# A change to a kernel

A Trainium2 kernel in raw Bass. Each change is traced through the code before it is run; then its result is given, and at the end why.

## The inputs

From the reference program:

~~~python
D_MODEL = 1024
BATCH = 1
SEQ = 256
DEPTH = 1
PLE_DIM = 256
EPS = 1e-6
ROPE_THETA = 10000.0
MOBA_HEADS = 8
MOBA_HEAD_DIM = 64
MOBA_BLOCK = 256
MOBA_TOPK = 3
MOBA_Q_CHUNK = 16
MOBA_WIDTH = MOBA_HEADS * MOBA_HEAD_DIM
MLA_HEADS = 8
MLA_Q_LORA = 256
MLA_KV_LORA = 128
MLA_NOPE_DIM = 64
MLA_ROPE_DIM = 32
MLA_V_DIM = 64
MLA_QK_DIM = MLA_NOPE_DIM + MLA_ROPE_DIM
MLA_WIDTH = MLA_HEADS * MLA_V_DIM
MLA_Q_BLOCK = 128
N_EXPERTS = 32
TOP_K = 4
D_EXPERT = 1024
SWIGLU_LIMIT = 7.0
SWIGLU_ALPHA = 1.702
EXPERT_ROW_BLOCK = 128
IN_SPLITS = (MOBA_WIDTH, MOBA_WIDTH, MOBA_WIDTH, MLA_Q_LORA, MLA_KV_LORA, MLA_ROPE_DIM, D_MODEL, D_MODEL)
D_IN = 3 * MOBA_WIDTH + MLA_Q_LORA + MLA_KV_LORA + MLA_ROPE_DIM + 2 * D_MODEL
CHUNK = 64
N_MEM = 256
MEM_HEADS = 4
MEM_HEAD_DIM = D_MODEL // MEM_HEADS
MIX_WIDTH = D_MODEL
HG_WIDTH = MIX_WIDTH // 2
HG_HEADS = 4
HG_HEAD_DIM = HG_WIDTH // HG_HEADS
SB_WIDTH = MIX_WIDTH - HG_WIDTH
SB_HEADS = 8
SB_BLOCK = 128
D_FF = 2816
def setup_inputs(seed=0):
    out = dict(first_inputs(seed))
    for name, value in second_inputs(seed + 1).items():
        if name != "x":
            out[name + "_2"] = value
    return out
def setup_inputs(seed=0):
    import zlib
    import numpy as np
    out = dict(_drawn_inputs(seed))
    spreads = {}
    factors = {'moba_q_norm': 3.197,
     'moba_k_norm': 4.007,
     'mla_q_lat_norm': 8.0,
     'mla_kv_lat_norm': 4.194,
     'mla_q_norm': 3.175,
     'mla_k_norm': 4.929,
     'b_gate_up': 8.0,
     'b_down': 8.0,
     'g_ple': 8.0,
     'ffn1_norm_2': 7.203,
     'mix_norm_2': 3.469,
     'hg_gnorm_2': 8.0,
     'sb_gnorm_2': 29.698,
     'mem_q_norm_2': 8.0,
     'mem_kv_norm_2': 8.0,
     'ffn2_norm_2': 22.838}
    for name, (base, spread) in spreads.items():
        noise = np.random.default_rng([zlib.crc32(name.encode()), seed]).standard_normal(out[name].shape)
        drawn = base * np.exp(spread * noise) if base else spread * noise
        out[name] = __import__('jax').numpy.asarray(drawn.astype(out[name].dtype))
    for name, factor in factors.items():
        out[name] = (out[name] * factor).astype(out[name].dtype)
    return out
~~~

## The kernel

This version passes the check below. Parts that the changes do not touch are left out, as marked.

~~~python
from contextlib import ExitStack
from typing import NamedTuple
import numpy as np
import concourse.bass as bass
from concourse import mybir
F32 = mybir.dt.float32
F32R = mybir.dt.float32r
BF16 = mybir.dt.bfloat16
I32 = mybir.dt.int32
ALU = mybir.AluOpType
ACT = mybir.ActivationFunctionType
AXX = mybir.AxisListType.X
S, D, EPS = 256, 1024, 1e-6
NE, DE, CAP = 32, 1024, 64
DFF = 2816
C_ID, C_CM, C_LT, C_NGE, C_ONE, C_IOTA, C_RC, C_RS, C_MC, C_MS, C_SEL, C_HM = (
# ... lines 17 to 28 left out
    for half, cc, cs in ((32, C_RC, C_RS), (16, C_MC, C_MS)):
# ... lines 30 to 64 left out
NS = 5
# ... lines 66 to 71 left out
class Plan:
    def __init__(self):
        self.parts, self.of = [], {}
# ... lines 75 to 108 left out
        for x, c0 in (("hv", 1024), ("hg", 1536)):
# ... lines 110 to 118 left out
    def add(self, key, parts, expert=-1, split=True):
        self.of[key] = [len(self.parts) + i for i in range(len(parts))]
        self.parts += [Part(name, expert, k0, k, c0, n, split) for name, k0, k, c0, n in parts]
    def ffn(self, f):
        for b in range(DFF // 256):
            for i, x in enumerate(("gate", "up")):
                self.add((f, x, b), [(f + "_w_gu_2", 0, 8, i * DFF + b * 256, 256)])
# ... lines 126 to 138 stand in the diff
    def __init__(self, name, sem, known):
        self.name, self.sem, self.known, self.new = name, sem, known, {}
        self.last = None
    def stage(self, name):
        self.at, self.n = self.sem(f"{self.name}_{name}_done"), 0
    def now(self, *keys):
        self.n += 1
        for k in keys:
            assert k not in self.new, k
            self.new[k] = (self.at, self.n)
        self.last = self.at, self.n
        return self.at, 1
    def __getitem__(self, key):
        if key in self.new:
            return self.new[key]
        if not self.known:
            return self.sem("unknown"), 1
        name, n = self.known[key]
        return self.sem(name), n
# ... lines 158 to 161 left out
def build(nc, d, out, known):
    plan = Plan()
    parts, of = plan.parts, plan.of
    with ExitStack() as ctx:
        named = {}
        def sem(name):
            if name not in named:
                named[name] = ctx.enter_context(nc.semaphore(name))
            return named[name]
# ... lines 171 to 191 left out
        PS = ctx.enter_context(nc.psum_tensor("PS", [128, 8, 512], F32))
# ... lines 193 to 200 left out
        def W(o, *shape):
            return view(Wt, o, shape)
# ... lines 203 to 214 left out
        def bc(ap, shape, *axes):
            for a in axes:
                ap = ap.unsqueeze(a)
            return ap.to_broadcast(shape)
        def rows(w, k0, nk, c0, n):
            return w[k0 * 128:(k0 + nk) * 128, c0:c0 + n].rearrange("(k p) n -> p k n", p=128)
        stat_at = [0]
        def stats(n):
            o = stat_at[0]
# ... lines 224 to 235 stand in the diff
            return held(ring_r, i, 0)
        def chunks(v, i):
            return v.rearrange("p (k n) -> p k n", k=parts[i].k)
        pe, act, dve, pool = (Count(n, sem, known.get(n)) for n in ("pe", "act", "dve", "pool"))
        def ready(i):
            if not parts[i].split:
                return loaded[plan.slot[i]], plan.load_n[i]
            return (dve if plan.on_vector(i) else pool)["lo", i]
        (x_in0, x_in1, id_in, colv_in, rowv_in, tables_in, hm_in, bgu_in, bd_in, wr_in, p_in, mem_in, final_in, out_done) = (
            sem(n + "_loaded") for n in ("x0", "x1", "ident", "colv", "rowv", "tables", "hm", "b_gu", "b_down",
                                         "w_router", "p", "mem", "final_norm", "out"))
# ... lines 247 to 252 stand in the diff
            return v[:, 0], v[:, 1], v
        xT = halves(xr)
        ident, lt, one, nge = C(C_ID, 128), C(C_LT, 128), C(C_ONE, 128), C(C_NGE, 128)
        xs = W(12096, 2, D)
# ... lines 257 to 287 left out
        hT32 = W(18240, 8, 256)
        hnl, hnh, rn = R32(0, 2, D), R32(2048, 2, D), ss_of["out"]
# ... lines 290 to 292 left out
        PW = [R32(9728 + 256 * i, 256) for i in range(2)]
        gm, sg, uc = W(10240, 512), W(10752, 512), W(11264, 512)
        hh = gm
        HT = W(11776, 4, 128)
# ... lines 297 to 299 left out
        bd, wr = Wt[0:32, BD:BD + 1024], W(WR, 8, 32)
# ... lines 301 to 303 left out
        coef, coefo, rm = (W(R0 + 208 + 64 * i, 2, 32) for i in range(3))
# ... lines 305 to 307 left out
        cT = Wt[0:32, R0 + 624:R0 + 880]
        cs = stats(2)
        BY, BG, BU, BDN, BM = 0, 4, 5, 6, 7
# ... lines 311 to 316 stand in the diff
        ob2 = [xr32[:, 2048 * i:2048 * i + 2048].rearrange("p (k m) -> p k m", k=2) for i in range(2)]
        oh = W(20288, 8, 256)
        ogm, osg, ouc = W(10240, 256), W(10752, 256), W(11264, 256)
        obr, obc, oco = Wt[0:16, 12288:12416], W(12416, 16), W(12432, 2)
        normed = W(0, 2, D)
# ... lines 322 to 325 left out
        hT = (R32(6144, 22, 256), R32(6144 + 5632, 22, 256))
# ... lines 327 to 337 left out
        mix_xT = (R32(12288, 8, 256), R32(14336, 8, 256))
# ... lines 339 to 374 left out
        oT = (R32(4096, 8, 256), R32(6144, 8, 256))
# ... lines 376 to 387 left out
        def tensor(e):
            def turn_pair(src, c0, m, bank, key):
                for c in range(m):
                    for h in range(2):
                        o = PS[:, bank, c * 256 + h * 128:c * 256 + h * 128 + 128]
                        t = e.transpose(o, src[:, h, (c0 + c) * 128:(c0 + c + 1) * 128], ident)
                t.then_inc(*pe.now(key))
            def tok(lT, of_w, h, o, key, chunk=None, nk=8):
                kper = nk // len(of_w)
                hs = slice(h * 128, (h + 1) * 128)
                for k in range(nk):
                    i, kk = of_w[k // kper], k % kper
                    if h == 0 and kk == 0:
                        e.wait_ge(*ready(i))
# ... lines 402 to 408 left out
            def tok_part(lT, of_w, part, h, o, key, waits=()):
                i, hs = of_w[part], slice(h * 128, (h + 1) * 128)
                nk = parts[i].k
                if h == 0 and i:
                    e.wait_ge(*ready(i))
                whi, wlo = chunks(hi(i), i), chunks(lo(i), i)
                for kk in range(nk):
                    k = part * nk + kk
                    if waits and kk % 2 == 0:
                        e.wait_ge(*waits[kk // 2])
                    if h == 0 and i == 0:
                        e.wait_ge(*dve["lo", 0, kk])
# ... lines 421 to 424 left out
                t.then_inc(*pe.now(*([key] if last else [(key, part)]), *([("w", i)] if h else [])))
            def feat(rT, i, bank, key, chunk=None):
                e.wait_ge(*ready(i))
# ... lines 428 to 437 left out
            def feat_halves(rT, i, bank, key, chunk=None):
                e.wait_ge(*ready(i))
# ... lines 440 to 450 left out
            def tok_both(lT, i, bank, key):
                e.wait_ge(*ready(i))
                whi, wlo = chunks(hi(i), i), chunks(lo(i), i)
                nk = parts[i].k
                for h in range(2):
                    hs, o = slice(h * 128, (h + 1) * 128), PS[:, bank, h * 256:(h + 1) * 256]
# ... lines 457 to 515 left out
            def turn_probs(a):
                for n in range(2):
                    e.wait_ge(*dve[a, "probs", n])
                for h in range(8):
# ... lines 520 to 523 left out
                    if h % 4 == 3:
                        t.then_inc(*pe.now((a, "turned", h // 4)))
# ... lines 526 to 592 left out
            for g in range(8):
# ... lines 594 to 598 left out
                for j in range(2):
                    hh_ = 2 * g + j
                    src = qb4 if hh_ < 8 else kb4
# ... lines 602 to 643 left out
            def logits(k):
                e.wait_ge(*(dve if k // 2 % 2 else act)["hT", k // 2, k % 2])
                for h in range(2):
# ... lines 647 to 654 stand in the diff
                    t = e.transpose(PS[:, 4 + c // 2, (c % 2) * 256 + h * 128:(c % 2) * 256 + h * 128 + 128],
# ... lines 656 to 667 stand in the diff
            for i in range(4):
                e.wait_ge(*(dve if i % 2 else act)["hT", i, 1])
            e.wait_ge(*act["bias_2", 64])
# ... lines 671 to 684 left out
            t.then_inc(*pe.now("rsb"))
# ... lines 686 to 694 left out
            def spread(n):
                g, i = n // 4, n % 4
                e.wait_ge(*pool["PGb", g])
                for h in range(2):
                    e.matmul(PS[:, BDN, h * 128:(h + 1) * 128], PGb[g % 2][:, h, i, :], identb[:, :], start=True, stop=True,
                             skip_group_check=True)
                for h in range(2):
# ... lines 702 to 736 stand in the diff
                if n not in MEM_T + MEM_KV + (P_T,) + PLE_PROJ:
                    return
# ... lines 739 to 757 left out
            def down(n):
                for kp in range(2):
# ... lines 760 to 767 stand in the diff
                                         stop=kp == 1 and kk == 3, skip_group_check=True)
                    t.then_inc(*pe.now(("w", w), *([("dn", n)] if kp == 1 else [])))
            def combine(n):
                e.wait_ge(*dve["YR", n])
                for half in (YRh, YRl):
# ... lines 773 to 778 left out
            def combine_last():
                n = NE - 1
                e.wait_ge(*dve["YR", n])
                for dh in range(2):
                    for h in range(2):
# ... lines 784 to 787 left out
                        t.then_inc(*pe.now(("y", h, dh)))
            def spilled(n):
# ... lines 790 to 792 left out
                e.transpose(PS[:, 5, 0:16], obr, ident[0:16, 0:16]).then_inc(o_pe, 1)
# ... lines 794 to 811 left out
            def crowded():
                e.wait_ge(*act["PW", CHECK])
                e.wait_ge(*act["HT", CHECK - 1])
                e.wait_ge(*dve["cs", CHECK])
                e.wait_ge(*dve["counts"])
                most = e.value_load(cnt[0:1, 32:33], min_val=0, max_val=S)
                with e.If(most > CAP):
                    with e.Fori(0, NE) as n:
                        m = e.value_load(cnt[0:1, bass.ds(n, 1)], min_val=0, max_val=S)
# ... lines 821 to 830 stand in the diff
                    crowded()
                gate_up(n)
                if n == 0:
# ... lines 834 to 841 stand in the diff
                    down(n - 1)
                if g + 1 < NE // 4:
                    e.wait_ge(*(dve["XG", (n - 1) // 4 + 1, (n - 1) % 4] if n else dve["cT"]))
                    if n in MEM_T + (P_T,):
                        e.wait_ge(*dve["beside", n])
# ... lines 847 to 877 stand in the diff
                             [dve["pleT", 2 * part + i] for i in range(2)] if h == 0 else ())
            def ple_last(part, h):
                tok_part(xT, of["ple_gate", 1], part, h, PS[:, 2 + h, :], ("ple", 1, h))
            for part, h in ((0, 0), (0, 1), (1, 0)):
                ple_last(part, h)
            def ffn(f, xT):
                for blk in range(1, 11):
                    for x in ("gate", "up"):
                        if blk == 1 and x == "up":
                            e.wait_ge(*dve[f + "N", 3])
                        if blk == 2 and x == "up":
                            e.wait_ge(*act[f, "silu", 0])
                            e.wait_ge(*dve[f, "hT", 0])
                        if blk > 2:
                            e.wait_ge(*(act[f, "silu", blk - 2] if x == "gate" else dve[f, "hT", blk - 2]))
                        feat_halves(xT, of[f, x, blk][0], ffn_bank(x, blk), (f, x, blk),
# ... lines 894 to 900 stand in the diff
                    for kk, h in ((0, 0), (0, 1), (1, 0), (1, 1)):
                        c, hs = 2 * kp + kk, slice(h * 128, (h + 1) * 128)
                        for q, (z, half) in enumerate(((0, hi(w)), (0, lo(w)), (1, hi(w)))):
                            for nb in range(2):
                                t = e.matmul(PS[:, 4 + 2 * h + nb, :], hT[z][:, c, hs],
                                             chunks(half, w)[:, kk, nb * 512:(nb + 1) * 512], start=c == 0 and q == 0,
# ... lines 907 to 922 stand in the diff
            into("ple", 4, "ffn1T", xT2, ffn_two("ffn1"), lambda: ple_last(1, 1), 2)
            pe.stage("ffn1")
            ffn("ffn1", xT)
            for nb, h in ((0, 0), (0, 1), (1, 0)):
                ffn_last("ffn1", h, nb)
            into("mix", 0, "mixT", mix_xT, [(of["qf", 2 + c][0], 4 + c, ("qf", 2 + c)) for c in range(2)],
# ... lines 929 to 940 left out
            def sb_a(g):
                l, m, z = sb_views(g)
                for a in range(2):
                    hs = slice(64 * a, 64 * a + 64)
# ... lines 945 to 1032 left out
            def out_product(kh, nb, h):
                w = of["out2", kh][nb]
                if h == 0:
                    e.wait_ge(*ready(w))
                hs, o = slice(h * 128, (h + 1) * 128), PS[:, 4 + 2 * nb + h, :]
# ... lines 1038 to 1106 left out
        def scalar(e):
# ... lines 1108 to 1115 left out
            def turned(dst, i, bank, name, from_t, key):
                e.wait_ge(*pe[from_t])
                for c in range(2):
                    t = e.activation(dst[0][:, 2 * i + c, :], PS[:, bank, c * 256:(c + 1) * 256], ACT.Identity,
                                     scale=gain(name, 2 * i + c))
                    t.then_inc(*act.now((key, i, c)))
# ... lines 1122 to 1287 left out
            def spread(n):
                if n > 1:
                    e.wait_ge(*pe["comb", n - 2])
                e.wait_ge(*dve["cs", n])
                e.copy(PW[n % 2], PS[:, BDN, 0:256]).then_inc(*act.now(("PW", n)))
# ... lines 1293 to 1624 left out
        def vector(e):
# ... lines 1626 to 1632 left out
                        e.tensor_tensor(lo(j), raw(j), hi(j).bitcast(F32), ALU.subtract).then_inc(*dve.now(("lo", j)))
            def turned(dst, i, bank, name, key):
                e.wait_ge(*act[key, i, 1])
                for c in range(2):
                    t = e.scalar_tensor_tensor(out=dst[1][:, 2 * i + c, :], in0=PS[:, bank, c * 256:(c + 1) * 256],
                                               scalar=gain(name, 2 * i + c), in1=dst[0][:, 2 * i + c, :].bitcast(F32),
                                               op0=ALU.mult, op1=ALU.subtract)
                t.then_inc(*dve.now((key, i)))
# ... lines 1641 to 1697 left out
            def probs(a, n):
                c0, p = (0, P1) if n else (8, P0)
# ... lines 1700 to 1755 left out
            for i, m in ((0, 2), (1, 1)):
                e.wait_ge(*pe["lat_t", i])
                e.tensor_tensor(latT[:, 2 * i:2 * i + m, :], PS[:, 4 + i, 0:m * 256].rearrange("p (c t) -> p c t", c=m),
                                bc(gain("mla_q_lat_norm", 2 * i, m), [128, m, 256], 2), ALU.mult).then_inc(*dve.now(("latT", i)))
# ... lines 1760 to 1771 left out
            e.tensor_copy(kb4[:, :, :, 64:96], bc(cc[:, :, 384:416], [128, 2, 8, 32], 2)).then_inc(*dve.now("k_pe"))
# ... lines 1773 to 1789 left out
            def row_gain(v, n):
                e.tensor_tensor(v, v, bc(R("mla_" + n + "_norm", 96), [128, 16, 96], 1), ALU.mult).then_inc(*dve.now(n + "b_gain"))
# ... lines 1792 to 1796 left out
            e.tensor_tensor(kb, kb, bc(ss_k, [128, 16, 96], 2), ALU.mult).then_inc(*dve.now("kb_n"))
# ... lines 1798 to 1823 left out
            for g in range(2):
                e.wait_ge(*pe["mla", "turned", g])
# ... lines 1826 to 1848 left out
            def residual(name, h, nb, bank, key, scale=None):
                e.wait_ge(*pe[key])
                o = x[:, h, nb * 512:(nb + 1) * 512]
                if scale is None:
                    t = e.tensor_tensor(o, PS[:, bank, :], o, ALU.add)
                else:
                    t = e.scalar_tensor_tensor(out=o, in0=PS[:, bank, :], scalar=scale, in1=o, op0=ALU.mult, op1=ALU.add)
                t.then_inc(*dve.now(("x_" + name, h, nb)))
            lo_to(24)
            for p0, key in ((0, "bias_1"), (64, "bias_2")):
                e.wait_ge(*act["bias_1", 64] if p0 else act["bias_hi"])
                e.tensor_tensor(bgu[p0:96, :], bgu[p0:96, :], bgub[p0:96, :], ALU.subtract).then_inc(*dve.now((key, "rest")))
# ... lines 1861 to 1864 left out
            def x_chunks(i):
                e.wait_ge(*pe["x_t", i])
                for c in range(2):
                    e.tensor_scalar(hT32[:, 2 * i + c, :], PS[:, 4 + i, c * 256:c * 256 + 256], gain("g_ffn", 2 * i + c), None,
                                    ALU.mult).then_inc(*dve.now(("hT", i, c)))
            residual("out", 0, 1, 2, ("out", 1, 0))
            x_chunks(1)
            e.memset(lgx[:, :, 32:36], -2e38).then_inc(*dve.now("fill"))
            residual("out", 1, 1, 3, ("out", 1, 1))
            dve.stage("experts")
# ... lines 1875 to 1885 stand in the diff
                                       in1=R("b_router", 32), op0=ALU.mult, op1=ALU.add).then_inc(*dve.now(("lg", h)))
            e.wait_ge(*dve.last)
# ... lines 1888 to 1893 left out
                e.match_replace(out=rep[:, h, :], in_to_replace=m8[:, h, :], in_values=lgx[:, h, :],
                                imm_value=-3e38).then_inc(*dve.now(("rep", h)))
# ... lines 1896 to 1902 stand in the diff
            def places(g):
                if g:
                    e.wait_ge(*pe["gather", g - 1, 3])
                    e.wait_ge(*pool["PGb", g - 1])
                for h in range(2):
                    e.tensor_tensor(PGr4[:, h], bc(C(C_IOTA, 64), [128, 4, 64], 1), bc(rm[:, h, 4 * g:4 * g + 4], [128, 4, 64], 2),
                                    ALU.is_equal).then_inc(*dve.now(("PG", g, h)))
            def gathered(g, i, bank):
                e.wait_ge(*pe["gather", g, i])
                e.tensor_tensor(XG[g % 2][:, 2 * i:2 * i + 2, :], PS[:, bank, :].rearrange("p (c t) -> p c t", c=2),
                                bc(gain("g_ffn_pairs", 2 * i, 2), [128, 2, 256], 2), ALU.mult).then_inc(*dve.now(("XG", g, i)))
            def slot_weights(n):
                e.wait_ge(*pe["spread", n])
                e.tensor_reduce(cs[:, n % 2:n % 2 + 1], PS[:, BDN, 256:259], AXX, ALU.add).then_inc(*dve.now(("cs", n)))
            def rows_rest(n):
                e.wait_ge(*act["YR", n])
                e.tensor_tensor(YRl, PS[:, BDN, :], YRh.bitcast(F32), ALU.subtract).then_inc(*dve.now(("YR", n)))
# ... lines 1920 to 1943 left out
            def crowded():
                e.wait_ge(*dve["counts"])
# ... lines 1946 to 1958 left out
            def beside(n):
                if n in MEM_T:
                    j = MEM_T.index(n)
                    hs = slice((j // 2) * 128, (j // 2) * 128 + 128)
                    e.wait_ge(*act["beside", n])
                    for c in range(4):
                        k = 4 * (j % 2) + c
                        t = e.scalar_tensor_tensor(out=mT[1][:, k, hs], in0=PS[:, BM, c * 128:(c + 1) * 128],
                                                   scalar=gain("mem_kv_norm_2", k), in1=mT[0][:, k, hs].bitcast(F32),
                                                   op0=ALU.mult, op1=ALU.subtract)
                    t.then_inc(*dve.now(("beside", n)))
                elif n == P_T:
                    e.wait_ge(*act["beside", n])
# ... lines 1972 to 1978 stand in the diff
            e.tensor_reduce(sm_r, coef, AXX, ALU.add).then_inc(*dve.now("coef_s"))
            e.wait_ge(*dve.last)
# ... lines 1981 to 1990 stand in the diff
                if z < 2:
                    e.wait_ge(*dve.last)
                    e.tensor_tensor(c_rest, v, c3[:, :, :, z], ALU.subtract).then_inc(*dve.now(("c_rest", z)))
                    e.wait_ge(*dve.last)
            e.scalar_tensor_tensor(out=coefo, in0=rk, scalar=float(CAP), in1=coef, op0=ALU.is_ge,
# ... lines 1996 to 1998 left out
            e.tensor_reduce(cnt[:, 32:33], cnt[:, 0:32], AXX, ALU.max).then_inc(*dve.now("counts"))
            gathered(0, 3, first_gathers[3])
            e.wait_ge(*pe["coef_t"])
            e.tensor_copy(cT, PS[0:32, BM, 0:256]).then_inc(*dve.now("cT"))
            for n in range(NE):
                g, i = n // 4, n % 4
                if i == 0 and g + 1 < NE // 4:
                    places(g + 1)
# ... lines 2007 to 2014 stand in the diff
                e.wait_ge(*dve["cs", n])
                e.scalar_tensor_tensor(out=sg, in0=gm, scalar=cs[:, n % 2:n % 2 + 1], in1=sg, op0=ALU.mult,
                                       op1=ALU.mult).then_inc(*dve.now(("glu", n)))
                e.wait_ge(*dve.last)
                e.scalar_tensor_tensor(out=hh, in0=uc, scalar=1.0, in1=sg, op0=ALU.add, op1=ALU.mult).then_inc(*dve.now(("hh", n)))
# ... lines 2020 to 2041 left out
            def ple_out(b, h):
                o, r, q = x[:, h, b * 512:(b + 1) * 512], pp[:, h, b * 512:(b + 1) * 512], PS[:, 2 * b + h, :]
                e.wait_ge(*act["ple", b, h])
                e.tensor_tensor(q, q, r, ALU.mult).then_inc(*dve.now(("ple_g", b, h)))
                e.wait_ge(*dve.last)
                e.tensor_tensor(o, q, o, ALU.add).then_inc(*dve.now(("x_ple", h, b)))
            def factor(name):
                e.wait_ge(*act["sq_" + name, 1, 1])
                token_factor(ss_of[name], SUMS[name], name)
            def times_factor(o, ps, key):
# ... lines 2052 to 2067 stand in the diff
            lo_to(of["ple_gate", 1][1])
            lo_to(first)
# ... lines 2070 to 2077 stand in the diff
            lo_to(first + 2)
            renormed("ple", 4, "ffn1_norm_2", xT, "ffn1N")
            def lower_bound():
                e.tensor_tensor(mxx, ra, rb, ALU.max).then_inc(*dve.now("lb_max"))
                e.wait_ge(*dve.last)
                e.tensor_tensor(lb, ra, mxx, ALU.subtract).then_inc(*dve.now("lb_0"))
                e.tensor_tensor(eb, rb, mxx, ALU.subtract).then_inc(*dve.now("lb_in"))
# ... lines 2085 to 2092 left out
            def ffn(f):
                for blk in range(11):
# ... lines 2095 to 2113 left out
                    e.wait_ge(*act[f, "hT", blk])
                    e.wait_ge(*dve.last)
                    hv, lv = (z[:, 2 * blk:2 * blk + 2, :] for z in hT)
                    e.tensor_tensor(lv, u, hv.bitcast(F32), ALU.subtract).then_inc(*dve.now((f, "hT", blk)))
                if f == "ffn1":
                    lower_bound()
                for kp in range(9):
                    lo_to(min(of[f, "down", kp][0] + 3, len(parts) - 1))
                lo_to(min(of[f, "down", 10][0] + 2, len(parts) - 1))
            def ffn_out(f, after, h, nb):
                residual(after, h, nb, 4 + 2 * h + nb, (f, "down", h, nb), 0.5)
            dve.stage("ffn1")
# ... lines 2126 to 2136 stand in the diff
            dve.stage("mix")
            for c in range(2):
                ps = PS[:, 4 + c, :]
# ... lines 2140 to 2142 left out
            def decays(n):
# ... lines 2144 to 2148 left out
                e.tensor_tensor(e0, mid, b0, ALU.subtract).then_inc(*dve.now(("diff0", n)))
                e.tensor_tensor(e1, b1, mid, ALU.subtract).then_inc(*dve.now(("diffs", n)))
# ... lines 2151 to 2221 left out
            e.tensor_tensor(e4[:, :, 0, :], b4[:, :, 0, 127:128].to_broadcast([128, 4, 128]), b4[:, :, 0, :],
                            ALU.subtract).then_inc(*dve.now("half_diff0"))
# ... lines 2224 to 2239 left out
            def out_norm(what, v, ss, s2, dst, dd, key):
# ... lines 2241 to 2245 left out
                e.tensor_tensor(dst, v, bc(ss, [128, 1024 // dd, dd], 2), ALU.mult).then_inc(*dve.now(key))
# ... lines 2247 to 2255 left out
            lo_to(of["out2", 0][1])
            for i in range(2):
                turned(xT, i, i, "mix_gains", "mixedT")
# ... lines 2259 to 2267 stand in the diff
            lo_to(of["mem_q", 2][0])
            dve.stage("memory")
            def mem_query(c):
# ... lines 2271 to 2278 left out
            def mem_probs(hd):
# ... lines 2280 to 2283 left out
                e.tensor_tensor(P, P, bc(m_sm[hd], [128, 2, 256], 2), ALU.mult).then_inc(*dve.now(("mem_P", hd)))
            def mem_values(hd):
                e.wait_ge(*act["oT", hd])
                e.tensor_tensor(oT[1][:, 2 * hd:2 * hd + 2, :], PS[:, hd, :].rearrange("p (j t) -> p j t", j=2),
                                oT[0][:, 2 * hd:2 * hd + 2, :].bitcast(F32), ALU.subtract).then_inc(*dve.now(("oT", hd)))
# ... lines 2289 to 2303 left out
            lo_to(of["mem_o", 0][1])
            for hd in range(4):
                mem_values(hd)
            lo_to(of["mem_o", 1][1])
            for h in range(2):
# ... lines 2309 to 2318 stand in the diff
            lo_to(of["mem_o", 1][1] + 3)
            renormed("ffn2", 4, "ffn2_norm_2", xT2, "ffn2N")
            dve.stage("ffn2")
            ffn("ffn2")
# ... lines 2323 to 2335 left out
        def gpsimd(e):
            made = [0]
            def lo_to(i):
                while made[0] <= i:
                    j = made[0]
                    made[0] += 1
                    if parts[j].split and not plan.on_vector(j):
                        e.wait_ge(*act["hi", j])
                        e.tensor_tensor(lo(j), raw(j), hi(j).bitcast(F32), ALU.subtract).then_inc(*pool.now(("lo", j)))
# ... lines 2345 to 2352 left out
            e.tensor_copy(identb[:, :], ident).then_inc(*pool.now("identb"))
# ... lines 2354 to 2358 left out
            e.dma_start(bd, d["b_down"]).then_inc(bd_in, 16)
            e.dma_start(wr, rows(d["w_router"], 0, 8, 0, 32)).then_inc(wr_in, 16)
            e.dma_start(mem, d["mem_2"][0:128, :]).then_inc(mem_in, 16)
            for g in range(NE // 4):
                e.wait_ge(*dve["PG", g, 1])
                if g > 1:
                    e.wait_ge(*pe["spread", 4 * g - 5])
# ... lines 2366 to 2377 left out
            e.dma_start(final_g, d["final_norm_2"].to_broadcast([128, D])).then_inc(final_in, 16)
        def sync(e):
# ... lines 2380 to 2382 left out
            def load_to(i):
                while made[0] <= i:
# ... lines 2385 to 2387 left out
                    if plan.after[j] is not None:
                        e.wait_ge(*pe["w", plan.after[j]])
                    if p.name in PACKED:
                        src = w[p.c0 // p.n].rearrange("p (k n) -> p k n", k=p.k)
                    elif p.expert < 0:
# ... lines 2393 to 2399 stand in the diff
                    e.sem_clear(s)
                for s in o_go.values():
                    e.sem_inc(s, 1)
                e.dma_start(obr, d["b_gate_up"][bass.ds(n, 1), :].rearrange("a (c p) -> (a c) p", p=128)).then_inc(o_bias, 16)
                for j in range(8):
                    if j >= 2:
                        e.wait_ge(o_pe, 1 + j - 1)
                    for i in range(2):
                        src = d["w_gate_up"][bass.ds(n, 1), :, i * DE + j * 128:i * DE + j * 128 + 128]
                        e.dma_start(ob[j % 2][:, i, :, :], src.rearrange("a (k p) m -> p (a k) m", p=128)).then_inc(o_dma[j % 2], 16)
                for j in range(4):
                    e.wait_ge(o_pe, 8 + j if j < 2 else 9 + j - 1)
                    src = d["w_down"][bass.ds(n, 1), j * 256:(j + 1) * 256, :]
                    e.dma_start(ob2[j % 2], src.rearrange("a (k p) m -> p (a k) m", p=128)).then_inc(o_dma[j % 2], 16)
                e.wait_ge(o_v, 2 + 8 * 5 + 4)
            e.wait_ge(*dve["counts"])
# ... lines 2416 to 2463 left out
~~~

## The check

Each version is built for the chip and then run in the instruction-level simulator with its race detector on. The run must end, and the outputs must be finite and agree with the reference within bounds. A version can fail by a data race, a semaphore race, a deadlock, NaN or inf, wrong values, a read of memory that it has not written, or a refusal by the build. The simulator fills memory that was never written with NaN and refuses most reads of bytes that still belong to an earlier tile.

## Change 1, to the kernel above

~~~diff
--- before.py
+++ after.py
@@ -126,13 +126,15 @@
         for k in range(DFF // 256):
             self.add((f, "down", k), [(f + "_w_down_2", 2 * k, 2, 0, 1024)])
     def place(self):
-        self.spare = self.of["gate_up", 0][0] + NS
-        ring = [i for i in range(len(self.parts)) if i != self.spare]
+        self.apart = self.of["gate_up", 0][3]
+        self.spare = self.of["gate_up", 0][0] + NS + 1
+        ring = [i for i in range(len(self.parts)) if i not in (self.apart, self.spare)]
         self.slot, self.after, self.load_n = ({} for _ in range(3))
         for j, i in enumerate(ring):
             self.slot[i], self.load_n[i] = j % NS, 16 * (j // NS + 1)
             self.after[i] = ring[j - NS] if j >= NS else None
         self.slot[self.spare], self.load_n[self.spare], self.after[self.spare] = NS, 16, self.of["out", 1][1]
+        self.slot[self.apart], self.load_n[self.apart], self.after[self.apart] = NS + 1, 32, None
     def on_vector(self, i):
         return i != self.of["ple_gate", 0][0]
 class Count:
@@ -224,12 +226,16 @@
             stat_at[0] += n
             assert stat_at[0] <= 640
             return stat[:, o:o + n]
-        loaded = [sem(f"ring{i}_loaded") for i in range(NS)] + [sem("spare_loaded")]
+        loaded = [sem(f"ring{i}_loaded") for i in range(NS)] + [sem("spare_loaded"), sem("apart_loaded")]
         def held(t, i, o):
             o += plan.slot[i] * SLOT
             return t[:, o:o + parts[i].k * parts[i].n]
         def raw(i):
             return xr32[:, :] if i == plan.spare else held(ring_t, i, 0)
+        def raw_chunk(i, kk):
+            if i == plan.apart:
+                return (W(6144, 2048), W(20288, 2048))[kk]
+            return chunks(raw(i), i)[:, kk, :]
         def hi(i):
             return held(ring_r, i, SLOT // 2)
         def lo(i):
@@ -247,6 +253,8 @@
         o_dma, o_pe, o_v, o_a = [sem("o_dma0"), sem("o_dma1")], sem("o_pe"), sem("o_v"), sem("o_a")
         o_go = {n: sem(f"o_go_{n}") for n in ("pe", "dve", "act")}
         o_bias = sem("o_bias")
+        tail = of["down", NE - 1][1]
+        tail_in = [sem(f"tail{k}_loaded") for k in range(3)]
         x = x_t[:, :].rearrange("p (h n) -> p h n", h=2)
         xr = xr_t[:, :].rearrange("p (s c t) -> p s c t", s=2, c=8)
         def halves(v):
@@ -311,6 +319,10 @@
         RNK, LGT = 1, 2
         RSB = PS[:, LGT, 256:512]
         first_gathers = (BM, BDN, 0, 3)
+        def bank_g(n):
+            return BY if n == 1 else BG
+        def bank_u(n):
+            return BY + 3 if n == 1 else BU
         rk = PS[:, RNK, 0:64].rearrange("p (h e) -> p h e", h=2)
         pT = (R32(14336, 2, 256), R32(14848, 2, 256))
         ob = [xr32[:, 2048 * i:2048 * i + 2048].rearrange("p (a k m) -> p a k m", a=2, k=8) for i in range(2)]
@@ -647,8 +659,6 @@
                     t = e.matmul(PS[:, LGT, h * 32:(h + 1) * 32], hT32[:, k, h * 128:(h + 1) * 128], wr[:, k, :],
                                  start=k + h == 0, stop=k == 7, skip_group_check=True)
                 return t
-            for k in range(4):
-                logits(k)
             for h in range(2):
                 e.wait_ge(*dve["x_out", h, 1])
                 for c in range(4, 8):
@@ -656,12 +666,14 @@
                                     x[:, h, c * 128:(c + 1) * 128], ident)
                     if h and c % 2:
                         t.then_inc(*pe.now(("x_t", c // 2)))
+                for k in (2 * h, 2 * h + 1):
+                    logits(k)
             for k in range(4, 8):
                 t = logits(k)
             t.then_inc(*pe.now("logits"))
             def biases(n):
                 one_e = selb[0:96, n:n + 1].to_broadcast([96, 64])
-                for bank, c0 in ((BG, 0), (BU, DE)):
+                for bank, c0 in ((bank_g(n), 0), (bank_u(n), DE)):
                     for hf in range(2):
                         e.matmul(PS[hf * 64:hf * 64 + 64, bank, :], one_e, bgub[0:96, c0 + hf * 512:c0 + hf * 512 + 512],
                                  start=True, stop=False, skip_group_check=True)
@@ -702,35 +714,49 @@
                     t = e.matmul(PS[:, BDN, 256:259], PGb[g % 2][:, h, i, :], c3[:, h, n, :], start=h == 0, stop=h == 1,
                                  skip_group_check=True)
                 t.then_inc(*pe.now(("spread", n)))
+            def turned_rows(n):
+                e.wait_ge(*dve["hh", n])
+                for j in range(4):
+                    t = e.transpose(PS[:, BG, j * 128:(j + 1) * 128], hh[:, j::4], ident)
+                t.then_inc(*pe.now(("hh_t", n)))
+                if n + 1 < NE:
+                    if n:
+                        e.wait_ge(*dve["YR", n - 1])
+                    else:
+                        e.wait_ge(*act["PW", 0])
+                        e.wait_ge(*dve["cs", 0])
+                    spread(n + 1)
             def gate_up(n):
                 g, i = n // 4, n % 4
+                if n > 1:
+                    e.wait_ge(*act["HT", n - 1])
                 if n:
-                    e.wait_ge(*act["HT", n - 1])
                     biases(n)
                 if n == 0:
                     e.wait_ge(*act["hnh", 1])
-                    e.wait_ge(*dve["hnl", 0])
-                    e.wait_ge(*dve["hnl_first"])
+                    e.wait_ge(*dve["hnl", 1, 0])
                     gather(0, 0, first_gathers[0])
-                    e.wait_ge(*dve["hnl", 1])
                 for kp in range(4):
                     if n == 0 and kp < 3:
+                        e.wait_ge(*dve["hnl", 1, min(kp + 1, 2)])
                         gather(0, kp + 1, first_gathers[kp + 1])
                     elif n == 0:
                         e.wait_ge(*dve["coef"])
                         for h in range(2):
                             t = e.transpose(PS[0:32, BM, h * 128:(h + 1) * 128], coef[:, h, :], ident)
                         t.then_inc(*pe.now("coef_t"))
+                    if n == 1 and kp == 2:
+                        turned_rows(0)
                     w = of["gate_up", n][kp]
                     e.wait_ge(*ready(w))
                     if i == 0:
                         e.wait_ge(*dve["XG", g, kp])
                     for kk in range(2):
-                        for bank, c0 in ((BG, 0), (BU, DE)):
+                        for bank, c0 in ((bank_g(n), 0), (bank_u(n), DE)):
                             for hf in range(2):
                                 t = e.matmul(PS[hf * 64:hf * 64 + 64, bank, :],
                                              XG[g % 2][:, 2 * kp + kk, i * 64:(i + 1) * 64],
-                                             chunks(raw(w), w)[:, kk, c0 + hf * 512:c0 + hf * 512 + 512], start=False,
+                                             raw_chunk(w, kk)[:, c0 + hf * 512:c0 + hf * 512 + 512], start=False,
                                              stop=kp == 3 and kk == 1, skip_group_check=True)
                     t.then_inc(*pe.now(("w", w), *([("gu", n)] if kp == 3 else [])))
             def beside(n):
@@ -760,8 +786,11 @@
                     if kp:
                         beside(n + 1)
                     w = of["down", n][kp]
-                    e.wait_ge(*ready(w))
+                    if w != tail:
+                        e.wait_ge(*ready(w))
                     for kk in range(4):
+                        if w == tail:
+                            e.wait_ge(*((tail_in[kk], 16) if kk < 3 else ready(w)))
                         for dh in range(2):
                             t = e.matmul(PS[dh * 64:dh * 64 + 64, BDN, :], HT[:, kk, kp * 64:kp * 64 + 64],
                                          chunks(raw(w), w)[:, kk, dh * 512:(dh + 1) * 512], start=kp == 0 and kk == 0,
@@ -821,10 +850,9 @@
                         with e.If(m > CAP):
                             spilled(n)
                 e.wait_ge(*dve["crowded"])
-            def down_biases(h):
-                for dh in range(2):
-                    e.matmul(PS[:, BY + 2 * h + dh, :], cT[:, h * 128:(h + 1) * 128], bd[:, dh * 512:(dh + 1) * 512],
-                             start=True, stop=False, skip_group_check=True)
+            def down_bias(h, dh):
+                e.matmul(PS[:, BY + 2 * h + dh, :], cT[:, h * 128:(h + 1) * 128], bd[:, dh * 512:(dh + 1) * 512],
+                         start=True, stop=False, skip_group_check=True)
             for n in range(NE):
                 g, i = n // 4, n % 4
                 if n == CHECK:
@@ -834,8 +862,12 @@
                     e.wait_ge(*dve["c3"])
                     spread(0)
                 if n == 1:
+                    e.wait_ge(*dve["counts"])
                     e.wait_ge(*dve["hT_n"])
-                    down_biases(1)
+                    e.wait_ge(bd_in, 16)
+                    for h in range(2):
+                        down_bias(h, 1 - h)
+                    e.wait_ge(*act["HT", 0])
                 if n:
                     e.wait_ge(*act["PW", n])
                     e.wait_ge(*dve["cs", n])
@@ -847,31 +879,25 @@
                     elif n in MEM_KV:
                         e.wait_ge(*act["beside", n])
                     gather(g + 1, i, BM)
-                if n == 0:
-                    e.wait_ge(*dve["counts"])
-                    e.wait_ge(bd_in, 16)
-                    down_biases(0)
-                e.wait_ge(*dve["hh", n])
-                for j in range(4):
-                    t = e.transpose(PS[:, BG, j * 128:(j + 1) * 128], hh[:, j::4], ident)
-                t.then_inc(*pe.now(("hh_t", n)))
-                if n + 1 < NE:
-                    if n:
-                        e.wait_ge(*dve["YR", n - 1])
-                    else:
-                        e.wait_ge(*act["PW", 0])
-                        e.wait_ge(*dve["cs", 0])
-                    spread(n + 1)
+                if n:
+                    turned_rows(n)
+                if n == 1:
+                    for h in range(2):
+                        down_bias(h, h)
                 if n:
                     combine(n - 1)
             e.wait_ge(*act["HT", NE - 1])
             down(NE - 1)
             combine_last()
             pe.stage("ple")
-            for i in range(4):
+            for nb in range(2):
                 for h in range(2):
-                    e.wait_ge(*dve["x_after", h, i // 2])
-                turn_pair(x, 2 * i, 2, 4 + i, ("ple_t", i))
+                    e.wait_ge(*dve["x_after", h, nb])
+                    for c in range(4 * nb, 4 * nb + 4):
+                        t = e.transpose(PS[:, 4 + c // 2, (c % 2) * 256 + h * 128:(c % 2) * 256 + h * 128 + 128],
+                                        x[:, h, c * 128:(c + 1) * 128], ident)
+                        if h and c % 2:
+                            t.then_inc(*pe.now(("ple_t", c // 2)))
             for part in range(2):
                 for h in range(2):
                     tok_part(xT, of["ple_gate", 0], part, h, PS[:, h, :], ("ple", 0, h),
@@ -894,7 +920,7 @@
                                     f + "N" if blk == 1 and x == "gate" else None)
                 e.wait_ge(*dve[f, "hT", 9])
                 e.wait_ge(*act[f, "silu", 10])
-                for kp in range(10):
+                for kp in range(9):
                     w = of[f, "down", kp][0]
                     e.wait_ge(*ready(w))
                     e.wait_ge(*dve[f, "hT", kp])
@@ -907,16 +933,19 @@
                                              stop=False, skip_group_check=True)
                     t.then_inc(*pe.now(("w", w)))
             def ffn_last(f, h, nb, end=False):
-                w = of[f, "down", 10][0]
                 hs = slice(h * 128, (h + 1) * 128)
-                if h + nb == 0:
-                    e.wait_ge(*ready(w))
-                    e.wait_ge(*dve[f, "hT", 10])
-                for kk in range(2):
-                    for z, half in ((0, hi(w)), (0, lo(w)), (1, hi(w))):
-                        t = e.matmul(PS[:, 4 + 2 * h + nb, :], hT[z][:, 20 + kk, hs],
-                                     chunks(half, w)[:, kk, nb * 512:(nb + 1) * 512], start=False, stop=kk == 1 and z == 1,
-                                     skip_group_check=True)
+                for kp in (9, 10):
+                    w = of[f, "down", kp][0]
+                    if h + nb == 0:
+                        e.wait_ge(*ready(w))
+                        e.wait_ge(*dve[f, "hT", kp])
+                    for kk in range(2):
+                        for z, half in ((0, hi(w)), (0, lo(w)), (1, hi(w))):
+                            t = e.matmul(PS[:, 4 + 2 * h + nb, :], hT[z][:, 2 * kp + kk, hs],
+                                         chunks(half, w)[:, kk, nb * 512:(nb + 1) * 512], start=False,
+                                         stop=kp == 10 and kk == 1 and z == 1, skip_group_check=True)
+                    if end and kp == 9:
+                        t.then_inc(*pe.now(("w", w)))
                 t.then_inc(*pe.now((f, "down", h, nb), *([("w", w)] if end else [])))
             def ffn_two(f):
                 return [(of[f, x, 0][0], i, (f, x, 0)) for i, x in enumerate(("gate", "up"))]
@@ -1875,11 +1904,13 @@
             e.wait_ge(*act["sq_out", 1, 1])
             token_factor(rn, SUMS["out"], "out")
             x_chunks(3)
-            def normed_rest(h, c0, c1, key):
+            def normed_rest(h, part):
+                c0, c1 = ((0, 256), (256, 512), (512, D))[part]
                 e.wait_ge(*act["hnh", h])
                 e.scalar_tensor_tensor(out=hnl[:, h, c0:c1], in0=x[:, h, c0:c1], scalar=rn[:, h:h + 1],
-                                       in1=hnh[:, h, c0:c1].bitcast(F32), op0=ALU.mult, op1=ALU.subtract).then_inc(*dve.now(key))
-            normed_rest(0, 0, D, ("hnl", 0))
+                                       in1=hnh[:, h, c0:c1].bitcast(F32), op0=ALU.mult,
+                                       op1=ALU.subtract).then_inc(*dve.now(("hnl", h, part)))
+            normed_rest(0, 0)
             e.wait_ge(*pe["logits"])
             for h in range(2):
                 e.scalar_tensor_tensor(out=lgx[:, h, 0:32], in0=PS[:, LGT, h * 32:(h + 1) * 32], scalar=rn[:, h:h + 1],
@@ -1896,7 +1927,7 @@
             e.wait_ge(*dve.last)
             e.tensor_tensor(mask, rep[:, :, 0:32], lgx[:, :, 0:32], ALU.not_equal).then_inc(*dve.now("mask"))
             e.tensor_scalar(nmx, m8[:, :, 0], -1.0, None, ALU.mult).then_inc(*dve.now("nmx"))
-            normed_rest(1, 0, 256, "hnl_first")
+            normed_rest(1, 0)
             e.wait_ge(*pe["rank"])
             e.scalar_tensor_tensor(out=rm, in0=rk, scalar=1.0, in1=mask, op0=ALU.add, op1=ALU.mult).then_inc(*dve.now("rm"))
             e.wait_ge(*dve.last)
@@ -1972,7 +2003,13 @@
                     e.tensor_tensor(pT[1], PS[:, BM, :].rearrange("p (c t) -> p c t", c=2), pT[0].bitcast(F32),
                                     ALU.subtract).then_inc(*dve.now(("beside", n)))
             places(0)
-            normed_rest(1, 256, D, ("hnl", 1))
+            normed_rest(0, 1)
+            normed_rest(1, 1)
+            for i in range(2):
+                gathered(0, i, first_gathers[i])
+                normed_rest(i, 2)
+            e.wait_ge(*pe["rsb"])
+            e.tensor_tensor(hT32, hT32, bc(RSB, [128, 8, 256], 1), ALU.mult).then_inc(*dve.now("hT_n"))
             e.wait_ge(*act["coef", 1])
             e.tensor_tensor(coef, coef, mask, ALU.mult).then_inc(*dve.now("coef_m"))
             e.wait_ge(*dve.last)
@@ -1981,10 +2018,6 @@
             e.reciprocal(sm_r, sm_r).then_inc(*dve.now("coef_i"))
             e.wait_ge(*dve.last)
             e.tensor_tensor(coef, coef, bc(sm_r, [128, 2, 32], 2), ALU.mult).then_inc(*dve.now("coef"))
-            for i in range(2):
-                gathered(0, i, first_gathers[i])
-            e.wait_ge(*pe["rsb"])
-            e.tensor_tensor(hT32, hT32, bc(RSB, [128, 8, 256], 1), ALU.mult).then_inc(*dve.now("hT_n"))
             gathered(0, 2, first_gathers[2])
             for z, v in enumerate((coef, c_rest, c_rest)):
                 e.tensor_copy(c3[:, :, :, z], v).then_inc(*dve.now("c3" if z == 2 else ("c3", z)))
@@ -2007,8 +2040,8 @@
                 if n in MEM_KV + PLE_PROJ:
                     lo_to(of["beside", n][0])
                 e.wait_ge(*pe["gu", n])
-                e.tensor_scalar(gm, PS[:, BG, :], 7.0, None, ALU.min).then_inc(*dve.now(("gm", n)))
-                e.tensor_scalar(uc, PS[:, BU, :], 7.0, -7.0, ALU.min, ALU.max).then_inc(*dve.now(("uc", n)))
+                e.tensor_scalar(gm, PS[:, bank_g(n), :], 7.0, None, ALU.min).then_inc(*dve.now(("gm", n)))
+                e.tensor_scalar(uc, PS[:, bank_u(n), :], 7.0, -7.0, ALU.min, ALU.max).then_inc(*dve.now(("uc", n)))
                 if n == 0:
                     slot_weights(0)
                 e.wait_ge(*act["sg", n])
@@ -2052,16 +2085,19 @@
                 e.tensor_tensor(o, ps.rearrange("p (c t) -> p c t", c=2), bc(RS, [128, 2, 256], 1), ALU.mult).then_inc(*dve.now(key))
             def renormed(name, base, gain_name, dst, key):
                 e.wait_ge(*act["RS", name])
+                def what_is_left(i):
+                    e.wait_ge(*act["xN", name, i])
+                    e.tensor_tensor(dst[1][:, 2 * i:2 * i + 2, :], PS[:, base + i, :].rearrange("p (c t) -> p c t", c=2),
+                                    dst[0][:, 2 * i:2 * i + 2, :].bitcast(F32), ALU.subtract).then_inc(*dve.now((key, i)))
                 for i in range(4):
                     for c in range(2):
                         ps = PS[:, base + i, c * 256:(c + 1) * 256]
                         t = e.scalar_tensor_tensor(out=ps, in0=ps, scalar=gain(gain_name, 2 * i + c), in1=RS, op0=ALU.mult,
                                                    op1=ALU.mult)
                     t.then_inc(*dve.now(("xn", name, i)))
-                for i in range(4):
-                    e.wait_ge(*act["xN", name, i])
-                    e.tensor_tensor(dst[1][:, 2 * i:2 * i + 2, :], PS[:, base + i, :].rearrange("p (c t) -> p c t", c=2),
-                                    dst[0][:, 2 * i:2 * i + 2, :].bitcast(F32), ALU.subtract).then_inc(*dve.now((key, i)))
+                    if i:
+                        what_is_left(i - 1)
+                what_is_left(3)
             first = of["ffn1", "gate", 0][0]
             ple_out(0, 0)
             ple_out(0, 1)
@@ -2070,8 +2106,8 @@
             ple_out(1, 0)
             for i in range(2):
                 turned(xT2, i, 4 + i, "ffn1_norm_2", "ffn1T")
+            ple_out(1, 1)
             lo_to(first + 1)
-            ple_out(1, 1)
             factor("ple")
             for i in (2, 3):
                 turned(xT2, i, 4 + i, "ffn1_norm_2", "ffn1T")
@@ -2126,11 +2162,11 @@
             ffn("ffn1")
             for nb, h in ((0, 0), (0, 1), (1, 0)):
                 ffn_out("ffn1", "mix", h, nb)
-            turned(mix_xT, 0, 0, "mix_norm_2", "mixT")
+            for i in range(2):
+                turned(mix_xT, i, i, "mix_norm_2", "mixT")
+            ffn_out("ffn1", "mix", 1, 1)
+            factor("mix")
             lo_to(of["qf", 0][0])
-            ffn_out("ffn1", "mix", 1, 1)
-            turned(mix_xT, 1, 1, "mix_norm_2", "mixT")
-            factor("mix")
             for i in (2, 3):
                 turned(mix_xT, i, i, "mix_norm_2", "mixT")
             renormed("mix", 0, "mix_norm_2", xT, "mixN")
@@ -2259,9 +2295,9 @@
             lo_to(of["mem_q", 1][0])
             for nb, h in ((0, 0), (0, 1), (1, 0)):
                 residual("mem", h, nb, 4 + 2 * nb + h, ("out2", nb, h))
-            turned(oT, 0, 0, "mem_q_norm_2", "mem_qT")
+            for i in range(2):
+                turned(oT, i, i, "mem_q_norm_2", "mem_qT")
             residual("mem", 1, 1, 7, ("out2", 1, 1))
-            turned(oT, 1, 1, "mem_q_norm_2", "mem_qT")
             factor("mem")
             for i in (2, 3):
                 turned(oT, i, i, "mem_q_norm_2", "mem_qT")
@@ -2309,10 +2345,10 @@
                 residual("ffn2", h, 0, h, ("mem_o", 0, h))
             lo_to(of["mem_o", 1][1] + 1)
             residual("ffn2", 0, 1, 2, ("mem_o", 1, 0))
-            turned(xT, 0, 4, "ffn2_norm_2", "ffn2T")
+            for i in range(2):
+                turned(xT, i, 4 + i, "ffn2_norm_2", "ffn2T")
+            residual("ffn2", 1, 1, 3, ("mem_o", 1, 1))
             lo_to(of["mem_o", 1][1] + 2)
-            residual("ffn2", 1, 1, 3, ("mem_o", 1, 1))
-            turned(xT, 1, 5, "ffn2_norm_2", "ffn2T")
             factor("ffn2")
             for i in (2, 3):
                 turned(xT, i, 4 + i, "ffn2_norm_2", "ffn2T")
@@ -2393,7 +2429,17 @@
                         src = rows(w, p.k0, p.k, p.c0, p.n)
                     else:
                         src = w[p.expert][p.k0 * 128:(p.k0 + p.k) * 128, :].rearrange("(p k) n -> p k n", p=128)
-                    e.dma_start(chunks(raw(j), j), src).then_inc(loaded[plan.slot[j]], 16)
+                    if j == plan.apart:
+                        e.wait_ge(*pe["merged_t", 3])
+                        e.wait_ge(*act["bias_2", 64])
+                        for kk in range(2):
+                            e.dma_start(raw_chunk(j, kk), src[:, kk, :]).then_inc(loaded[plan.slot[j]], 16)
+                    elif j == tail:
+                        for k in range(3):
+                            e.dma_start(chunks(raw(j), j)[:, k, :], src[:, k, :]).then_inc(tail_in[k], 16)
+                        e.dma_start(chunks(raw(j), j)[:, 3, :], src[:, 3, :]).then_inc(loaded[plan.slot[j]], 16)
+                    else:
+                        e.dma_start(chunks(raw(j), j), src).then_inc(loaded[plan.slot[j]], 16)
             load_to(of["down", CHECK - 2][1] + NS)
             def spilled(n):
                 for s in (*o_dma, o_pe, o_v, o_a, o_bias):
~~~

### Trace

1. The hunks, in order.
   - `place`: `apart` = gate_up 0 part 3 leaves the ring, and `spare` moves from g0+5 to g0+6 (g0 = first gate_up part).
   - `loaded` gains `apart_loaded`. `raw_chunk` maps the apart part to W 6144..8191 and 20288..22335.
   - Three `tail` semaphores are added.
   - `bank_g` and `bank_u` give expert 1 banks 0 and 3.
   - `logits(0..3)` are interleaved with the x transposes.
   - `turned_rows` is split out, and for n=0 it runs inside `gate_up(1)` at kp 2.
   - `hnl` gets three column parts, with matching waits.
   - The last down part is read in four chunks.
   - `down_bias` is split by bank.
   - `ple_t` transposes are ordered by nb, then h.
   - `ffn_last` takes kp 9 and 10.
   - Vector: `normed_rest`, the `gathered` order, the `renormed` interleave, and the places of several `lo_to`/residual/`turned` calls.
   - Sync: split loads for apart and tail.

2. Ring. Expert parts enter as g0, g1, g2, g4, g5, then g7 and on. Past the spare the ring index trails the part index by a constant, so `after[i]` is i-5, as before. Spare part g6 is expert data of 4096 floats per partition (k·n = 2·2048 or 4·1024), the same as g5. `loaded` has indices 0..6, and `NS + 1` = 6 exists. The slot count closes.

3. Does `apart_loaded` reach its wait value only when all has landed? Two DMAs add 16 each and `load_n` is 32, so 32 needs both in full. The part is unsplit, so `ready` returns that pair, and the reader uses `raw_chunk` with kk 0 and 1. `src[:, kk, :]` is 128 by 2048 and fits each half.

4. Who else holds those bytes? Before the load: sync waits `merged_t` 3 and `act["bias_2", 64]`, the last step of the printed bias chain hi, bias_1 rest, bias_1, bias_2 rest, bias_2. Printed views near them are `hT32` 18240..20287 (ends exactly at 20288), `oh` at 20288 (crowded branch only), and later-stage `hT` and `oT`. If an `XG` buffer lies at 6144, its second-buffer writes wait on `pe["gather", 1, 0]`, which PE issues after all of `gate_up(0)`; the Trainium skill on TensorE states that matmuls complete in program order, so that write follows the read. The definitions of `XG`, `BD`, `WR` and `bgu` are left out. This remains a residual risk.

5. Can the new sync wait deadlock? Merged transposes and biases need weights before g0, already passed in part order. `lo_to(24)` on Vector waits only for split parts. No cycle shows.

6. Logits. PE now does h=0 transposes after `x_out` (0,1), then logits 0 and 1, then h=1 after `x_out` (1,1), then 2 and 3. Bank 2 is the bank that `residual("out", 0, 1, 2, ...)` reads; that read is now finished before logits(0) writes there. Vector does x_chunks(1) before the second residual, so no wait turns back.

7. hnl. Gather 0 waits `("hnl",1,0)`; kp=0 waits part 1 for gather 1 (columns 256..511); kp=1 and 2 wait part 2 for columns 512 and up. Vector's order is (0,0), (1,0), places, (0,1), (1,1), gathered 0, (0,2), gathered 1, (1,2). Gathered 1 needs gather 1, which needs only (1,1). Gather 2 needs (1,2), which follows gathered 1. PE at kp=2 waits XG 2, which Vector reaches after `coef`; Vector's waits there do not need PE's kp 3. No cycle.

8. Banks at experts 0 and 1. Gathers use 7, 6, 0, 3. `gate_up(0)` waits XG 0..3 at its four kp, so banks 0 and 3 have been read before `biases(1)` writes them. `coef_t` writes bank 7 after XG 0. Does skipping `act["HT", 0]` for n=1 clobber bank 4? Gate 1 uses bank 0, and `turned_rows(0)` writes bank 4 only after `hh` 0, which follows gm 0. `HT` 0 is waited before `down(0)`, hence before `turned_rows(1)` writes bank 4 again. Expert 2 waits `HT` 1.

9. `hh` shares the bytes of `gm`. Vector's gm(1) waits `("gu",1)`, issued at kp 3, after the kp 2 transposes. It closes in PE order. `spread(1)` writes bank 6 after PW 0 and cs 0; Vector's slot weights for 1 can then proceed.

10. Down biases. After `gate_up(1)`: `down_bias(0,1)` hits bank 1, `down_bias(1,0)` bank 2. `counts` comes after the last read of `rk` in bank 1, and `hT_n` is the read of RSB in bank 2. Both are waited. `cT` was waited at n=0. Banks 0 and 3 get theirs after `turned_rows(1)`, whose `hh` 1 wait follows gm and uc of expert 1; `combine(0)` comes after. All four banks are started before accumulation.

11. Does crowded wait on something now later? It needs HT CHECK-1 and PW CHECK. The expression `CHECK - 2` in sync's load implies CHECK of at least 2, and those experts still turn their rows before the next `gate_up`.

12. Tail. kk 0..2 wait their own semaphore at 16, kk 3 the ring count. One 16 goes to the ring semaphore, so later counts hold. The w increment follows all chunks.

13. `ple_t`: bank 4/5 transposes after `x_after` (0,0), 6/7 after (0,1). Expert 31's YR and HT waits have passed. Increments fall at h=1, c odd, giving keys 0..3 once.

14. FFN. Part down 9 is now released only on the `end` call. The Vector reaches down10+2 before the residuals, whose ring predecessor is down 7, released in the loop. Only down10+4 needs down 9, and `ffn_last` does not wait on anything beyond its own two parts. hT 9 and 10 are awaited at h+nb == 0. The keys are unique, as at most one call per f passes `end`.

15. `renormed`: N(i-1) waits `xN` i-1, which should need xn i-1 only; the Scalar lines are left out. The `ple` hunk already had turned 0 and 1 before the last residual, and the mix, mem and ffn2 orders now match it. Columns 0..511 need only nb=0 residuals. The moves of `lo_to` later sit behind `ready`, and PE's last transposes need the residual that now comes first.

16. Weighing. No fault is established on printed lines. The riskiest new access is the apart load over borrowed bytes, closed by the `merged_t` and `bias_2` waits and, for what follows, by PE order before gather (1,0); the hidden Scalar order for mix and mem is second. The forecast is a pass.

Verdict before the run: it passes the check (chance of passing: 75 in 100).

### Result

The version failed with a data race.

~~~text
RaceCondition: Single-core race (core 0)
READ(work0_51) without proper synchronization with prior op WRITE(work0_51) which is DVE instruction #177, but this READ is only synchronized with DVE instructions through #176.
Prior Instruction I-9496 : DVE TensorTensor wait:S[dve_experts_done]>=29 out=[dt.float32@work0_51_set+15568:[[22400, 128], [1, 64]]] in=[dt.float32@work0_51_set+15568:[[22400, 128], [1, 64]], dt.float32@stat0_60_set+209:[[640, 128], [1, 2], [0, 32]]] op=AluOpType.mult  update:S[dve_experts_done]++1
Current Instruction I-9499 : DVE TensorCopy out=[dt.bfloat16@work2_53_set+31648:[[44800, 128], [3, 64]]] in=[dt.float32@work0_51_set+15568:[[22400, 128], [1, 64]]]  update:S[dve_experts_done]++1
~~~

## Trying a fix

The message names the TensorTensor multiply of `coef` by `sm_r` (I-9496, #177) and the first `c3` TensorCopy reading `coef` (I-9499), covered only through #176. The 29 is the multiply's own wait, for `coef_i`; its increment makes 30. Before the change, `gathered(0, 0, ...)` followed `coef`, and PE waited for `("XG", 0, 0)` before gather 2. Vector's wait for gather 2 therefore also covered `coef`. The change moved gathers 0 and 1 and `hT_n` ahead of the coefficient chain, so XG 0 now precedes `coef`, and gather 2 no longer implies it. The copy needs a count of at least `coef` before it. Placing that wait after `gathered(0, 2, ...)` keeps the new order. The later printed `c_rest` reads have their own `dve.last` waits, and `coef_t` waits for `coef`.

~~~diff
--- before.py
+++ after.py
@@ -2020,4 +2020,5 @@
             e.tensor_tensor(coef, coef, bc(sm_r, [128, 2, 32], 2), ALU.mult).then_inc(*dve.now("coef"))
             gathered(0, 2, first_gathers[2])
+            e.wait_ge(*dve["coef"])
             for z, v in enumerate((coef, c_rest, c_rest)):
                 e.tensor_copy(c3[:, :, :, z], v).then_inc(*dve.now("c3" if z == 2 else ("c3", z)))
~~~

The wait asks for count 30 of the experts stage, which the multiply itself supplies earlier in Vector's queue, so the copy is ordered behind it and no cycle can form. No increment, space or slot changes. Gather 2 needs nothing from `coef`. What remains is a second fault hidden behind the first: the left-out Scalar order, the borrowed bytes of the apart part, or the banks of expert 1. The printed waits cover these, so a pass is likelier than not. Chance of passing: 79 in 100.

The patched version passed the check.

The run confirms that the missing cover of `coef` was the fault; the patched version was not run on a chip. The patch cures it. The same wait just before `gathered(0, 2, ...)` would also cure it. The first `c3` copy now waits for the multiply to finish; nothing printed of the change is given up. The forecast's "The printed waits cover these" is too wide: the Scalar order and the definitions of `XG`, `BD`, `WR` and `bgu` are left out, so the printed waits do not show that order or all users of the borrowed bytes covered.

## Why change 1 failed

The rule: a Vector read must be covered by an explicit drain or by a wait that reaches the count of the Vector write it depends on, directly or through another engine, and place in the same queue is no such cover. Before the change, the cover was indirect. It ran from `coef` through `gathered(0, 0)` to PE's wait at kp 0, and back to Vector through gather 2.

On a chip, the Trainium skill on VectorE says the DRAIN after every DVE op does not make a same-engine read-after-write safe, but it measured one intervening DVE op as removing the stale read. Here `gathered(0, 2)` intervenes, so harm is unlikely. That is a measurement, not a guarantee, and this case was not run on a chip.

The trace in hindsight. Step 7 went wrong. It listed Vector's new order and wrote "PE at kp=2 waits XG 2, which Vector reaches after `coef`", but asked only about cycles. It never asked which wait ordered `coef` before `e.tensor_copy(c3[:, :, :, z], v)`. The printed code shows a wait on `dve.last` before the `coef` multiply and none on Vector's own count between that multiply and the first copy. Following `pe["gather", 0, 2]` back to `dve["XG", g, kp]` at kp 0 would have shown the loss.

Step 2 is also false in saying `after[i]` is i-5 past the spare. g7 follows g0, g10 follows g4 and g11 follows g5; the distance is 5 only from g12. This is harmless, because both loading and counts use the `plan` tables. The trace named no second fault, and the patched version, which adds one wait, showed none.

To carry over. When Vector work is moved across a producer whose consumer has no direct wait, follow each remaining wait back through the other engine and check that it still reaches the producer's count. A deadlock check of the new order does not answer that.
